# A change to a kernel

A Trainium2 kernel in raw Bass. Each change is traced through the code before it is run; then its result is given, and at the end why.

## The inputs

From the reference program:

~~~python
D_MODEL = 2048
BATCH = 1
SEQ = 512
DEPTH = 1
MEM_LEN = 256
HEAD_DIM = 128
N_CONV_GROUPS = 4
CONV_W = N_CONV_GROUPS * HEAD_DIM
CONV_K = 31
N_FOX_HEADS = 8
FOX_W = N_FOX_HEADS * HEAD_DIM
N_MEM_HEADS = 4
MEM_W = N_MEM_HEADS * HEAD_DIM
MIX_W = CONV_W + FOX_W + MEM_W
Q_BLOCK = 128
EPS = 1e-6
FORGET_BIAS_INIT = 2.0
SPLITS = (
    CONV_W,
    2 * CONV_W,
    3 * CONV_W,
    3 * CONV_W + FOX_W,
    3 * CONV_W + 2 * FOX_W,
    3 * CONV_W + 3 * FOX_W,
    3 * CONV_W + 3 * FOX_W + N_FOX_HEADS,
    3 * CONV_W + 4 * FOX_W + N_FOX_HEADS,
    3 * CONV_W + 4 * FOX_W + N_FOX_HEADS + MEM_W,
)
D_IN = 3 * CONV_W + 4 * FOX_W + N_FOX_HEADS + 2 * MEM_W
CHUNK = 64
MIX_WIDTH = D_MODEL
ATT_WIDTH = MIX_WIDTH // 2
HG_WIDTH = MIX_WIDTH - ATT_WIDTH
ATT_HEAD_DIM = 128
ATT_HEADS = ATT_WIDTH // ATT_HEAD_DIM
ATT_LEFT_CHUNKS = 8
ATT_BAND = ATT_LEFT_CHUNKS + 1
MAX_REL = 128
HG_EXPAND = 128
HG_HEADS = HG_WIDTH // HG_EXPAND
HG_KDIM = HG_EXPAND
def setup_inputs(seed=0):
    out = dict(first_inputs(seed))
    for name, value in second_inputs(seed + 1).items():
        if name != "x":
            out[name + "_2"] = value
    return out
def setup_inputs(seed=0):
    import zlib
    import numpy as np
    out = dict(_drawn_inputs(seed))
    spreads = {}
    factors = {'norm_g': 2.717,
     'mem_norm_g': 8.0,
     'b_f': 52.144,
     'conv_b': 7.751,
     'conv_ln_g': 5.496,
     'conv_ln_b': 8.0,
     'b_ada_2': 5.746,
     'q_norm_g_2': 8.0,
     'k_norm_g_2': 8.0,
     'rel_bias_2': 2.972,
     'lower_bounds_2': 2.842}
    for name, (base, spread) in spreads.items():
        noise = np.random.default_rng([zlib.crc32(name.encode()), seed]).standard_normal(out[name].shape)
        drawn = base * np.exp(spread * noise) if base else spread * noise
        out[name] = __import__('jax').numpy.asarray(drawn.astype(out[name].dtype))
    for name, factor in factors.items():
        out[name] = (out[name] * factor).astype(out[name].dtype)
    return out
~~~

## The kernel

This version passes the check below. Parts that the changes do not touch are left out, as marked.

~~~python
from contextlib import ExitStack
import concourse.bass as bass
from concourse import mybir
ALU = mybir.AluOpType
ACT = mybir.ActivationFunctionType
AX_X = mybir.AxisListType.X
F32 = mybir.dt.float32
F32R = mybir.dt.float32r
BF16 = mybir.dt.bfloat16
U16 = mybir.dt.uint16
P = 128
D = 2048
KT = D // P
S = 512
QT = S // P
MEM = 256
MT = MEM // P
CHUNK = 64
HCHUNK = P
NCH = S // HCHUNK
HALVES = (64, 32, 16, 8, 4, 2, 1)
NLEV = len(HALVES) + 1
# ... lines 23 to 27 left out
NATT = 8
# ... lines 29 to 38 left out
NEG = -1e30
# ... lines 40 to 73 left out
class Count:
    def __init__(self, sem, **per):
        self.sem, self.base, self.per = sem, {}, {}
        n = 0
        for name, (iters, _) in PHASES.items():
            self.base[name], self.per[name] = n, per.get(name, 0)
            n += iters * per.get(name, 0)
    def at(self, phase, i, k):
        return self.per[phase] * i + (1 + self.base[phase] + k)
class Order:
    def __init__(self, eng, sem):
        self.eng, self.sem, self.n = eng, sem, 0
    def step(self, ins):
        self.n += 1
        ins.then_inc(self.sem, 1)
    def settle(self):
        if self.n:
            self.eng.wait_ge(self.sem, self.n)
# ... lines 92 to 97 left out
def build(nc, wt, ada, bias, xT, memT, pw, cols_d, consts_d, starts_d, masks_d, spill, c_row, cum_rows, out):
    ctx = ExitStack()
    with ctx:
        def sb(name, shape, dt=F32, stack=ctx):
            return stack.enter_context(nc.sbuf_tensor(name, shape, dt))
        def sem(name):
            return ctx.enter_context(nc.semaphore(name))
# ... lines 105 to 110 left out
        raw = sb("raw", [P, 2, D])
        w_hi = sb("w_hi", [P, 2, D], F32R)
# ... lines 113 to 120 stand in the diff
        whole = sb("whole", [P, 4])
# ... lines 122 to 124 left out
        r1c = sb("r1c", [P, QT])
        stat = sb("stat", [P, 6, QT])
        ssq_a = sb("ssq_a", [P, S])
# ... lines 128 to 135 stand in the diff
        one_c, eps_c = col("one"), col("eps")
        mkv = sb("mkv", [P, 2, NMEMH, MEM])
# ... lines 138 to 142 left out
        mem_total, mem_norm = ssq_b[:, 0:MEM], ssq_b[:, MEM:2 * MEM]
# ... lines 144 to 152 left out
        second = ExitStack()
# ... lines 154 to 159 stand in the diff
        hq, hk, stage2 = hqk[:, 0, :], hqk[:, 1, :], hqk
        hb = sb("hb", [P, S], F32, third)
        heb = sb("heb", [P, S], F32, third)
        hqd = sb("hqd", [P, S], F32, third)
        hkd = sb("hkd", [P, S], F32, third)
        hz = sb("hz", [P, 2, S], F32, third)
        hd = sb("hd", [P, 2, S], F32, third)
        hvT = sb("hvT", [P, S], F32, third)
# ... lines 168 to 173 stand in the diff
        ps_p = ctx.enter_context(nc.psum_tensor("ps_p", [P, 2, S], F32))
        ps_s = ctx.enter_context(nc.psum_tensor("ps_s", [P, 2, S], F32))
        ps_t = ctx.enter_context(nc.psum_tensor("ps_t", [P, 2, S], F32))
        ps_o = ctx.enter_context(nc.psum_tensor("ps_o", [P, S], F32))
        ps_x = ctx.enter_context(nc.psum_tensor("ps_x", [P, S], F32))
        s_const = sem("s_const")
        s_cols = sem("s_cols")
        s_mem = [sem(f"s_mem{n}") for n in range(4)]
        s_first = [sem(f"s_first{n}") for n in range(4)]
        s_early = [sem(f"s_early{n}") for n in range(4)]
        first_hi = sem("first_hi")
        first_split = sem("first_split")
        quad_done = sem("quad_done")
        s_x = [sem(f"s_x{n}") for n in range(4)]
        s_raw = [sem("s_raw0"), sem("s_raw1")]
# ... lines 189 to 196 left out
        evac = [sem("evac0"), sem("evac1")]
        mem_split = sem("mem_split")
        moving = sem("moving")
        moving_hi = sem("moving_hi")
# ... lines 201 to 226 left out
        side_full = Count(sem("side_full"), xnorm=1, msum=1, mem=1, cums=1, fox=1, gate=2,
                     norm2=1, att=3, hg=3)
        side_free = Count(sem("side_free"), xnorm=1, msum=1, mem=1, cums=1, fox=1, gate=2,
                     norm2=1, att=3, hg=3)
        side_in = Count(sem("side_in"), xnorm=2, cums=1, gate=2, att=2, hg=1)
# ... lines 232 to 247 left out
        norm2_tiles = Count(sem("norm2_tiles"), norm2=16)
# ... lines 249 to 254 stand in the diff
        decay_exp = Count(sem("decay_exp"), hg=1)
        level_diff = Count(sem("level_diff"), hg=NLEV)
        level_exps = Count(sem("level_exps"), hg=NLEV)
        query_ready = Count(sem("query_ready"), hg=1)
        level_in = Count(sem("level_in"), hg=NLEV)
# ... lines 260 to 267 left out
        credited = [w_hi_done, w_split, proj_done, *evac, moving, moving_hi] + [
            c.sem for c in (
                qk_ready, scores_full, scores_free, max_ready, exp_done, probs_ready, probsT_full,
# ... lines 271 to 277 stand in the diff
        CAUSAL_T = [0, 512, 896, 1152]
# ... lines 279 to 288 left out
        def slot(phase, j):
            return (TILE0[phase] + j) % 2
        def loop(eng, phase, body, peel=0, head=0, order=None):
            n = PHASES[phase][0]
            def once(i):
                if order is not None:
                    order.again()
                body(i)
                if order is not None:
                    order.settle()
            if order is not None:
                order.settle()
            for i in range(head):
                once(i)
            if n - peel - head > 1:
                with eng.Fori(head, n - peel) as i:
                    once(i)
            else:
                peel = n - head
            for i in range(n - peel, n):
                once(i)
# ... lines 310 to 327 stand in the diff
                    return
                sp.wait_ge(w_split, t + ahead)
                s = (TILE0[phase] + j + ahead) % 2
                sp.dma_start(raw[:, s, :], wt[t + ahead]).then_inc(s_raw[s], 16)
# ... lines 332 to 380 left out
                sp.wait_ge(bias_used.sem, bias_used.at("att", i, 0))
# ... lines 382 to 390 left out
            sp.wait_ge(query_decayed.sem, query_decayed.at("hg", 7, 1))
# ... lines 392 to 404 left out
        def _(pe):
            mm = pe.matmul
            def project(phase, i, j, hi=act_hi, lo=act_lo, n=S, order=range(KT), hooks=None, use=None):
                s = slot(phase, j)
                pe.wait_ge(w_split, tile_no(phase, i, j) + 2)
                pe.wait_ge(evac[s], half(phase, i, j) + 1)
                for at, k in enumerate(order):
                    if use == "y":
                        pe.wait_ge(moving, 1 + KT + at + 1)
                    elif use == "h":
                        pe.wait_ge(h_odd, at // 2 + 1) if at % 2 else pe.wait_ge(moving, 1 + 2 * KT + at // 2 + 1)
                    elif use == "y2":
                        pe.wait_ge(moving, 1 + 2 * KT + KT // 2 + at + 1)
                    wh, wl = w_hi[:, s, k * P:(k + 1) * P], w_lo[:, s, k * P:(k + 1) * P]
                    o = ps_p[:, s, 0:n]
                    mm(o, wh, hi[:, k, 0:n], start=at == 0, stop=False)
                    mm(o, wh, lo[:, k, 0:n], start=False, stop=False)
                    last = mm(o, wl, hi[:, k, 0:n], start=False, stop=at == KT - 1)
                    if at == KT - 1:
                        last.then_inc(proj_done, 1)
                    if hooks and at in hooks:
                        hooks[at]()
            def side(phase, i, k, body):
                pe.wait_ge(side_free.sem, side_free.at(phase, i, k))
                body().then_inc(side_full.sem, 1)
            def turn_value(phase, i, k, src, n):
                def body():
                    pe.wait_ge(value_ready.sem, value_ready.at(phase, i, 1))
                    for t in range(n):
                        last = pe.transpose(ps_x[:, t * P:(t + 1) * P], src[:, t * P:(t + 1) * P], ident)
                    return last
                side(phase, i, k, body)
            pe.wait_ge(s_cols, 16)
            def mem_sum():
                pe.wait_ge(s_const, 32)
                pe.wait_ge(mem_added, KT)
                pe.wait_ge(mem_split, KT)
                return mm(ps_x[:, 0:MEM], ones, mem_total, start=True, stop=True)
            def x_sum():
                pe.wait_ge(s_const, 32)
                pe.wait_ge(side_in.sem, side_in.at("xnorm", 0, 2))
                mm(ps_x[:, :], ones, ssq_a[:, :], start=True, stop=False)
                return mm(ps_x[:, :], ones, r1[:, :], start=False, stop=True)
            def quad():
# ... lines 449 to 468 left out
# ... lines 469 to 490 stand in the diff
                pe.wait_ge(probsT_ready.sem, probsT_ready.at(phase, i, max(j - 1, 0)))
                for t in range(j, QT):
# ... lines 493 to 538 left out
            side("cums", 0, 0, c_columns)
            def fox(i):
# ... lines 541 to 550 stand in the diff
# ... lines 551 to 554 left out
            def channel_sum(k):
                def body():
                    pe.wait_ge(side_in.sem, side_in.at("gate", 0, k + 1))
# ... lines 558 to 579 left out
            def both_sums():
# ... lines 581 to 584 left out
                mm(ps_o[:, :], ones, wk[:, 3, :], start=False, stop=True)
                return mm(ps_x[:, :], ones, wk[:, 1, :], start=False, stop=True)
            side("norm2", 0, 0, both_sums)
# ... lines 588 to 599 stand in the diff
# ... lines 600 to 603 left out
            def hg(i):
                def level(n):
                    def body():
                        pe.wait_ge(scores_free.sem, scores_free.at("hg", i, max(n - 1, 0)))
                        if n:
                            pe.wait_ge(level_in.sem, level_in.at("hg", i, n + 1))
                            left = right = hz[:, (n - 1) % 2, :]
                        else:
                            pe.wait_ge(query_ready.sem, query_ready.at("hg", i, 1))
                            left, right = hk, hq
                        for t in range(QT):
                            c = slice(t * P, (t + 1) * P)
                            moving, o = (right[:, c], ps_s[:, 0, c]) if n == 0 else (
                                right_halves(right[:, c], HALVES[n - 1]),
                                blocks(ps_s[:, n % 2, t * P // 2:(t + 1) * P // 2], HALVES[n - 1]))
                            last = mm(o, left[:, c], moving, start=True, stop=True, skip_group_check=True)
                        last.then_inc(scores_full.sem, 1)
                    return body
                def turn_keys():
                    pe.wait_ge(level_in.sem, level_in.at("hg", i, 1))
# ... lines 624 to 627 left out
                    pe.wait_ge(side_free.sem, side_free.at("hg", i, 2))
                    pe.wait_ge(states_ready.sem, states_ready.at("hg", i, 0))
# ... lines 630 to 634 left out
                def within():
                    pe.wait_ge(heads_done.sem, heads_done.at("hg", i, 0))
                    pe.wait_ge(scores_masked.sem, scores_masked.at("hg", i, 1))
                    for t in range(QT):
                        mm(ps_o[:, t * P:(t + 1) * P], hvn[:, t, :], hA[:, t, :], start=t == 0, stop=False,
                           skip_group_check=True)
                def across():
                    pe.wait_ge(query_decayed.sem, query_decayed.at("hg", i, 1))
                    pe.wait_ge(states_ready.sem, states_ready.at("hg", i, 1))
                    for n in range(1, NCH):
                        c = slice(n * HCHUNK, (n + 1) * HCHUNK)
# ... lines 646 to 659 stand in the diff
# ... lines 660 to 662 left out
            def split(phase, i, j, ahead=1):
                t = tile_no(phase, i, j) + ahead
                if isinstance(t, int) and t >= NTILES:
                    return
                s = (TILE0[phase] + j + ahead) % 2
                act.wait_ge(s_raw[s], 16 * (half(phase, i, j + ahead) + 1))
                act.wait_ge(proj_done, t if not isinstance(t, int) else max(t, 1))
                fn(w_hi[:, s, :], raw[:, s, :], ACT.Copy).then_inc(w_hi_done, 1)
            def rows(dst, src, width, tmp):
                o.step(fn(tmp, src, ACT.Ln, scale=1.0 / width, bias=eps_c))
                o.settle()
                return fn(dst, tmp, ACT.Exp, scale=-0.5)
# ... lines 675 to 683 left out
            def sigmoid(phase, i, j, k, src, dst):
                if src is None:
                    act.wait_ge(proj_done, tile_no(phase, i, j) + 2)
                    src = ps_p[:, slot(phase, j), :]
                else:
                    act.wait_ge(gate_in.sem, gate_in.at(phase, i, k))
                softplus(dst, src).then_inc(gate_soft.sem, 1)
                act.wait_ge(gate_log.sem, gate_log.at(phase, i, k))
                fn(dst, dst, ACT.Exp).then_inc(gate_sig.sem, 1)
            act.wait_ge(s_cols, 16)
            def x_hi(g):
                for k in range(4 * g, 4 * g + 4):
                    if g == 0:
                        act.wait_ge(s_first[k], 16)
                        c = slice(k * S, (k + 1) * S)
                        fn(w_hi[:, 0, c], raw[:, 0, c], ACT.Copy).then_inc(first_hi, 1)
# ... lines 700 to 708 left out
            def mem_highs(g):
                act.wait_ge(s_mem[g], 16)
                for k in range(4 * g, 4 * g + 4):
                    fn(mem_hi[:, k, :], mem_raw[:, k, :], ACT.Identity, scale=col("mem_norm_g", k)).then_inc(mem_high, 1)
# ... lines 713 to 718 left out
# ... lines 719 to 734 stand in the diff
            loop(act, "conv", conv, head=2, order=o)
# ... lines 736 to 745 stand in the diff
            act.dma_start(cum_rows, cT[0:NFOX, :]).then_inc(s_cum_rows, 16)
            act.wait_ge(c_ready, 1)
# ... lines 748 to 758 stand in the diff
            act.wait_ge(proj_done, tile_no("mem", 3, 1) + 2)
# ... lines 760 to 762 left out
            act.dma_start(c_all[:, :], c_row.rearrange("p k -> (p k)").unsqueeze(0).broadcast_to([P, D])).then_inc(
# ... lines 764 to 767 left out
            def memh(i):
# ... lines 769 to 773 left out
                for t in range(QT):
                    e = fn(tp[:, 0, t * MEM:(t + 1) * MEM], ps_s[:, t // 2, t % 2 * MEM:(t % 2 + 1) * MEM], ACT.Exp,
                           bias=stat[:, 1, t:t + 1], accum_out=stat[:, 2, t:t + 1])
# ... lines 777 to 802 left out
            def value_out(phase, i, j, dst):
                act.wait_ge(proj_done, tile_no(phase, i, j) + 2)
                o.step(fn(dst, ps_p[:, slot(phase, j), :], ACT.Copy))
                o.settle()
                act.sem_inc(evac[slot(phase, j)], 1)
                act.sem_inc(value_ready.sem, 1)
# ... lines 809 to 816 left out
                    exps("fox", i, t, tp[:, 0, :])
# ... lines 818 to 859 left out
            act.wait_ge(heads_done.sem, heads_done.at("fox", 7, 1))
# ... lines 861 to 887 left out
            for k in range(KT):
                act.wait_ge(norm2_tiles.sem, norm2_tiles.at("norm2", 0, k + 1))
                h = h_ring[k % 2][k // 2 % 2]
                if k % 2 == 0:
                    fn(act_hi[:, k, :], h, ACT.Identity, bias=mod[:, k:k + 1]).then_inc(moving_hi, 1)
                else:
                    o.step(fn(h, h, ACT.Identity, bias=mod[:, k:k + 1]))
                    o.settle()
                    fn(act_hi[:, k, :], h, ACT.Copy).then_inc(h_full, 1)
            def att(i):
                def norm(j):
# ... lines 899 to 905 stand in the diff
                    o.settle()
                    act.sem_inc(side_free.sem, 1)
                    fn(wk[:, 1, :], wk[:, 1, :], ACT.Exp, scale=-0.5).then_inc(rms_rows.sem, 1)
# ... lines 909 to 916 left out
                    exps("att", i, t, tp2[:, 0, :])
                value_out("att", i, 2, qkv2[:, 2, :])
                split("att", i, 3)
                exps("att", i, 3, tp2[:, 0, :])
# ... lines 921 to 925 left out
            def hg(i):
                split("hg", i, 0)
                act.wait_ge(proj_done, tile_no("hg", i, 0) + 2)
                softplus(wk[:, 1, :], ps_p[:, slot("hg", 0), :]).then_inc(gate_soft.sem, 1)
                split("hg", i, 1)
                act.wait_ge(gate_log.sem, gate_log.at("hg", i, 1))
                act.wait_ge(level_in.sem, level_in.at("hg", i, 0))
                act.wait_ge(scores_full.sem, scores_full.at("hg", i, 0))
# ... lines 934 to 936 left out
                fn(hd[:, 0, :], wk[:, 0, :], ACT.Ln, scale=hcol[:, 1, bass.ds(i, 1)],
                   bias=hcol[:, 2, bass.ds(i, 1)]).then_inc(forget_log.sem, 1)
                act.wait_ge(decay_ready.sem, decay_ready.at("hg", i, 1))
                fn(heb[:, :], hb[:, :], ACT.Exp).then_inc(decay_exp.sem, 1)
                def level_exp(n):
                    act.wait_ge(level_diff.sem, level_diff.at("hg", i, n + 1))
# ... lines 943 to 949 left out
                sigmoid("hg", i, 1, 2, None, wk[:, 3, :])
                split("hg", i, 2)
# ... lines 952 to 963 stand in the diff
                o.settle()
                act.sem_inc(side_free.sem, 1)
                fn(ssq_a[:, :], ssq_a[:, :], ACT.Exp, scale=-0.5).then_inc(rms_rows.sem, 1)
# ... lines 967 to 970 left out
                    act.wait_ge(heads_done.sem, heads_done.at("hg", 7, 1))
                elif k == 0:
                    act.wait_ge(heads_done.sem, heads_done.at("hg", 7, 0))
# ... lines 974 to 979 left out
        def _(dve):
            o = Order(dve, own["dve"])
            tt, ts, stt = dve.tensor_tensor, dve.tensor_scalar, dve.scalar_tensor_tensor
            def do(ins):
                o.step(ins)
                o.settle()
            def split(phase, i, j, ahead=1):
                t = tile_no(phase, i, j) + ahead
                if isinstance(t, int) and t >= NTILES:
                    return
                s = (TILE0[phase] + j + ahead) % 2
                dve.wait_ge(w_hi_done, t + 2)
                tt(w_lo[:, s, :], raw[:, s, :], w_hi[:, s, :].bitcast(F32), ALU.subtract).then_inc(w_split, 1)
            def log_sigmoid(phase, i, j, k, dst):
                dve.wait_ge(gate_soft.sem, gate_soft.at(phase, i, k))
                stt(dst, ps_p[:, slot(phase, j), :], 0.0, dst, ALU.min, ALU.subtract).then_inc(gate_log.sem, 1)
                dve.wait_ge(gate_sig.sem, gate_sig.at(phase, i, k))
            dve.wait_ge(s_cols, 16)
            def x_lo(g):
                for k in range(4 * g, 4 * g + 4):
# ... lines 1000 to 1028 left out
            def mem_lows(g):
                for k in range(4 * g, 4 * g + 4):
                    dve.wait_ge(mem_high, k + 1)
                    dve.wait_ge(mem_sq, k + 1)
                    stt(mem_lo[:, k, :], mem_raw[:, k, :], col("mem_norm_g", k), mem_hi[:, k, :].bitcast(F32), ALU.mult,
                        ALU.subtract).then_inc(mem_split, 1)
# ... lines 1035 to 1039 left out
            x_sums(1)
# ... lines 1041 to 1048 stand in the diff
            l0, l1 = col("lower_bounds_2", 0, 8), col("lower_bounds_2", 8, 8)
            do(tt(hcol[:, 0, :], l0, l1, ALU.max))
            do(tt(hcol[:, 3, :], l0, hcol[:, 0, :], ALU.subtract))
            tt(hcol[:, 4, :], l1, hcol[:, 0, :], ALU.subtract).then_inc(conv_in, 1)
            banks = (ps_s[:, 0, :], ps_s[:, 1, :], ps_t[:, 0, :], ps_t[:, 1, :])
            dve.wait_ge(side_free.sem, side_free.at("xnorm", 0, 1))
            for n in range(2):
# ... lines 1056 to 1058 left out
                do(tt(upad[:, n, TAPS - 1:TAPS - 1 + S], banks[2 * n + 1], r1[:, :], ALU.mult))
# ... lines 1060 to 1068 stand in the diff
                dve.sem_inc(evac[s0], 1)
                log_sigmoid_z("conv", i, 1, wk[:, 1, :], wk[:, 0, :])
# ... lines 1071 to 1073 left out
                dve.wait_ge(proj_done, tile_no("conv", i, 1) + 2)
# ... lines 1075 to 1090 left out
            s = slot("flog", 0)
            dve.wait_ge(proj_done, tile_no("flog", 0, 0) + 2)
# ... lines 1093 to 1098 stand in the diff
            dve.wait_ge(gate_soft.sem, gate_soft.at("flog", 0, 1))
# ... lines 1100 to 1102 left out
            dve.tensor_tensor_scan(cT[0:NFOX, :], wk[0:NFOX, 3, :], wk[0:NFOX, 2, :], 0.0, ALU.mult,
                                   ALU.add).then_inc(side_in.sem, 1)
            dve.wait_ge(gate_soft.sem, gate_soft.at("flog", 0, 2))
# ... lines 1106 to 1113 stand in the diff
                    dve.wait_ge(side_free.sem, side_free.at("msum", 0, 1))
                dve.wait_ge(side_full.sem, side_full.at("mem", i, 0))
# ... lines 1116 to 1122 stand in the diff
                dve.sem_inc(evac[s1], 1)
            loop(dve, "mem", mem, head=1, order=o)
# ... lines 1125 to 1168 left out
            def soft_in(phase, i, t, add):
                dve.wait_ge(scores_full.sem, scores_full.at(phase, i, t + 1))
                pr = (tp if phase == "fox" else tp2)[:, 0, :]
# ... lines 1172 to 1177 stand in the diff
                dve.wait_ge(exp_done.sem, exp_done.at(phase, i, t + 1))
# ... lines 1179 to 1211 left out
                dve.wait_ge(proj_done, tile_no("fox", i, 0) + 2)
                do(stt(qkv[:, 0, :], ps_p[:, slot("fox", 0), :], SCALE, r1[:, :], ALU.mult, ALU.mult))
                dve.sem_inc(evac[slot("fox", 0)], 1)
# ... lines 1215 to 1218 left out
                dve.wait_ge(proj_done, tile_no("fox", i, 1) + 2)
                do(tt(qkv[:, 1, :], ps_p[:, slot("fox", 1), :], r1[:, :], ALU.mult))
                dve.sem_inc(evac[slot("fox", 1)], 1)
# ... lines 1222 to 1234 left out
                dve.wait_ge(heads_full.sem, heads_full.at("fox", i, 1))
# ... lines 1236 to 1329 left out
            for k in range(KT):
# ... lines 1331 to 1334 left out
                if k % 2:
# ... lines 1336 to 1341 stand in the diff
                    s = slot("att", j)
                    do(stt(qkv2[:, j, :], ps_p[:, s, :], gcol, wk[:, 1, :], ALU.mult, ALU.mult))
                    dve.sem_inc(evac[s], 1)
                    if j:
                        dve.sem_inc(qk_ready.sem, 1)
                def add_bias(t, e):
                    w = P * (t + 1)
                    n = min(w, 2 * P)
                    if w > n:
# ... lines 1351 to 1358 stand in the diff
                for t in range(3):
# ... lines 1360 to 1364 left out
                dve.wait_ge(max_ready.sem, max_ready.at("att", i, 4))
# ... lines 1366 to 1369 left out
                dve.wait_ge(heads_full.sem, heads_full.at("att", i, 1))
# ... lines 1371 to 1376 left out
            def hg(i):
                s = slot("hg", 0)
                split("hg", i, 0)
                dve.wait_ge(gate_soft.sem, gate_soft.at("hg", i, 1))
# ... lines 1381 to 1386 left out
                dve.wait_ge(gate_sig.sem, gate_sig.at("hg", i, 1))
                do(ts(hk, hk, hcol[:, 1, bass.ds(i, 1)], None, ALU.mult))
                dve.wait_ge(forget_log.sem, forget_log.at("hg", i, 1))
                dve.tensor_tensor_scan(hb[:, :], starts[:, :], hd[:, 0, :], 0.0, ALU.mult, ALU.add).then_inc(decay_ready.sem, 1)
                dve.wait_ge(decay_ready.sem, decay_ready.at("hg", i, 1))
# ... lines 1392 to 1394 left out
                        dve.wait_ge(level_in.sem, level_in.at("hg", i, n - 1))
# ... lines 1396 to 1406 left out
                def masked(n):
                    dve.wait_ge(scores_full.sem, scores_full.at("hg", i, n + 1))
                    o.note()
                    o.settle()
                    a, mask, b = hA[:, :, :], levels[:, n:n + 1, :], ps_s[:, 0, :].rearrange("p (t n) -> p t n", t=QT)
                    if n:
                        h = HALVES[n - 1]
                        a, mask = right_halves(a, h), right_halves(mask, h)
                        b = ps_s[:, n % 2, 0:S // 2].rearrange("p (t b n) -> p t b n", t=QT, n=h)
                    dve.copy_predicated(a, mask.broadcast_to(list(a.shape)), b).then_inc(scores_free.sem, 1)
                    dve.wait_ge(scores_free.sem, scores_free.at("hg", i, n + 1))
# ... lines 1418 to 1430 stand in the diff
                for n in range(1, NCH - 1):
                    if n == 1:
                        dve.wait_ge(kv_full.sem, kv_full.at("hg", i, 2))
                    last = n * HCHUNK + HCHUNK - 1
# ... lines 1435 to 1440 stand in the diff
                tt(Y[:, 8 + i, :], wk[:, 2, :], wk[:, 3, :], ALU.mult).then_inc(heads_done.sem, 1)
                dve.wait_ge(heads_done.sem, heads_done.at("hg", i, 1))
# ... lines 1443 to 1448 left out
            def out2(i):
                for j in range(2):
# ... lines 1451 to 1460 left out
                    dve.sem_inc(evac[s], 1)
                    dve.sem_inc(s_out, 1)
            loop(dve, "out2", out2, peel=1, order=o)
        @block.gpsimd
        def _(pool):
            o = Order(pool, own["pool"])
            tt = pool.tensor_tensor
            pool.wait_ge(s_cols, 16)
            for k in range(0, KT, 2):
                pool.wait_ge(sqs, k + 1)
# ... lines 1471 to 1475 left out
                ins.then_inc(sq_x if k < KT - 2 else side_in.sem, 1)
# ... lines 1477 to 1506 left out
                    pool.wait_ge(level_exps.sem, level_exps.at("hg", i, n + 1))
                    if n == 0:
                        pool.wait_ge(side_full.sem, side_full.at("hg", i, 0))
# ... lines 1510 to 1512 left out
                        pool.wait_ge(query_ready.sem, query_ready.at("hg", i, 1))
# ... lines 1514 to 1516 left out
                        pool.wait_ge(scores_full.sem, scores_full.at("hg", i, n - 1))
# ... lines 1518 to 1523 left out
                pool.wait_ge(decay_exp.sem, decay_exp.at("hg", i, 1))
                pool.wait_ge(heads_full.sem, heads_full.at("hg", i, 0))
                tt(hqd[:, :], hq[:, :], heb[:, :], ALU.mult).then_inc(query_decayed.sem, 1)
            loop(pool, "hg", hg, order=o)
            pool.wait_ge(level_in.sem, level_in.at("hg", 7, NLEV))
# ... lines 1529 to 1534 left out
def kernel(**inputs):
# ... lines 1536 to 1542 left out
    CW, FW = NCONV * P, NFOX * P
# ... lines 1544 to 1552 left out
    AW = NATT * P
    second = [t + h * P for h in range(NATT) for t in (0, AW, 2 * AW, 3 * AW)]
    second += [t + h * P for h in range(NHG) for t in (5 * AW, 4 * AW, 6 * AW, 7 * AW)]
    quad = np.stack([w1[:, c:c + P].reshape(4, 4, P, P).transpose(0, 2, 1, 3) for c in (CW, 0, CW + P, P)], axis=3)
    quad = quad.reshape(4, P, D)
# ... lines 1558 to 1582 left out
    consts = np.zeros((P, CONSTS), np.float32)
    consts[:, 0:P] = 1.0
# ... lines 1585 to 1603 stand in the diff
# ... lines 1604 to 1625 left out
~~~

## The check

Each version is built for the chip and then run in the instruction-level simulator with its race detector on. The run must end, and the outputs must be finite and agree with the reference within bounds. A version can fail by a data race, a semaphore race, a deadlock, NaN or inf, wrong values, a read of memory that it has not written, or a refusal by the build. The simulator fills memory that was never written with NaN and refuses most reads of bytes that still belong to an earlier tile.

## Change 1, to the kernel above

~~~diff
--- before.py
+++ after.py
@@ -113,8 +113,8 @@
         w_lo = sb("w_lo", [P, 2, D], F32R)
         cols = sb("cols", [P, NCOLS])
         consts = sb("consts", [P, CONSTS])
-        masks = sb("masks", [P, 3 + NLEV, P], BF16)
-        levels = masks[:, 3:3 + NLEV, :].bitcast(U16)
+        masks = sb("masks", [P, 1 + NLEV, P], BF16)
+        levels = masks[:, 1:1 + NLEV, :].bitcast(U16)
         mod = sb("mod", [P, 48])
         c_act = sb("c_act", [P, KT])
         halves = sb("halves", [P, 8])
@@ -128,8 +128,9 @@
         ssq_b = sb("ssq_b", [P, S])
         r1 = sb("r1", [P, S])
         wk = sb("wk", [P, 4, S])
+        ones_r = sb("ones_r", [P, P], F32R)
         ones, ident = consts[:, 0:P], consts[:, P:2 * P]
-        eye_b, causal_b, chunk_b = masks[:, 0, :], masks[:, 1, :], masks[:, 2, :]
+        causal_b = masks[:, 0, :]
         def col(name, k=0, n=1):
             return cols[:, COLS[name][0] + k:COLS[name][0] + k + n]
         h_ring = ((wk[:, 0, :], ssq_a[:, :]), (wk[:, 1, :], wk[:, 3, :]))
@@ -154,6 +155,8 @@
         qkv2 = sb("qkv2", [P, 4, S], F32, second)
         tp2 = sb("tp2", [P, 2, 1280], F32, second)
         bt = sb("bt", [P, 2 * P + 1], F32, second)
+        sq2_hi = sb("sq2_hi", [P, S], F32R, second)
+        sq2_lo = sb("sq2_lo", [P, S], F32R, second)
         second.close()
         third = ExitStack()
         hqk = sb("hqk", [P, 2, S], F32, third)
@@ -168,6 +171,8 @@
         hvn = sb("hvn", [P, QT, P], F32, third)
         hkn = sb("hkn", [P, QT, P], F32, third)
         hA = sb("hA", [P, QT, P], F32, third)
+        sq3_hi = sb("sq3_hi", [P, S], F32R, third)
+        sq3_lo = sb("sq3_lo", [P, S], F32R, third)
         hS = sb("hS", [P, NCH - 1, P], F32, third)
         starts = sb("starts", [P, S], F32, third)
         third.close()
@@ -249,6 +254,7 @@
         norm2_rows = Count(sem("norm2_rows"), norm2=3)
         norm2_mean = Count(sem("norm2_mean"), norm2=1)
         rms_rows = Count(sem("rms_rows"), att=2, hg=1)
+        squares_hi = Count(sem("squares_hi"), att=2, hg=1)
         bias_used = Count(sem("bias_used"), att=1)
         forget_log = Count(sem("forget_log"), hg=1)
         decay_ready = Count(sem("decay_ready"), hg=1)
@@ -271,7 +277,7 @@
                 probsT_ready, value_ready, heads_full, heads_done, gate_in, gate_soft, gate_log, gate_sig,
                 side_full, side_free, side_in, ln_ready, ln_soft, ln_log, ln_sig, pw_in, pw_full,
                 pw_done, squares_ready, squares_added, residual_tile, norm2_tiles, norm2_rows,
-                norm2_mean, rms_rows, bias_used, forget_log, decay_ready, decay_exp, level_diff,
+                norm2_mean, rms_rows, squares_hi, bias_used, forget_log, decay_ready, decay_exp, level_diff,
                 level_exps, query_ready, level_in, query_decayed, scores_masked, kv_full, states_ready)]
         own = {n: sem(f"own_{n}") for n in ("act", "dve", "pool")}
         CAUSAL = [128 * i * (i + 1) // 2 for i in range(QT)]
@@ -310,18 +316,18 @@
         block = ctx.enter_context(nc.Block())
         @block.sync
         def _(sp):
-            for c in credited:
-                sp.sem_inc(c, 1)
             sp.dma_start(cols[:, :], cols_d).then_inc(s_cols, 16)
-            for n in range(2):
-                sp.sem_inc(evac[n], 2)
-            sp.sem_inc(s_raw[0], 16)
             for k in range(4):
                 c = slice(k * S, (k + 1) * S)
                 sp.dma_start(raw[:, 0, c], wt[0][:, c]).then_inc(s_first[k], 16)
                 sp.dma_start(Y[:, k, :], xT[:, k, :]).then_inc(s_early[k], 16)
             sp.dma_start(raw[:, 1, :], wt[1]).then_inc(s_raw[1], 16)
             sp.dma_start(Y[:, 4:8, :], xT[:, 4:8, :]).then_inc(s_x[1], 16)
+            for c in credited:
+                sp.sem_inc(c, 1)
+            for n in range(2):
+                sp.sem_inc(evac[n], 2)
+            sp.sem_inc(s_raw[0], 16)
             def load(phase, i, j, ahead=3):
                 t = tile_no(phase, i, j)
                 if isinstance(t, int) and t + ahead >= NTILES:
@@ -469,22 +475,21 @@
             def mem(i):
                 project("mem", i, 0, mem_hi, mem_lo, MEM)
                 project("mem", i, 1, mem_hi, mem_lo, MEM, hooks={15: lambda: turn_value("mem", i, 0, wk[:, 3, :], MT)})
-            def sum_rows(src, phase, i, k):
+            def sum_rows(hi, lo, phase, i, k):
                 def body():
                     pe.wait_ge(side_in.sem, side_in.at(phase, i, k + 1))
-                    return mm(ps_x[:, :], ones, src, start=True, stop=True)
+                    mm(ps_x[:, :], ones_r[:, :], hi, start=True, stop=False)
+                    return mm(ps_x[:, :], ones_r[:, :], lo, start=False, stop=True)
                 return body
             quad()
             loop(pe, "conv", lambda i: [project("conv", i, j) for j in range(2)])
             project("flog", 0, 0, hooks={8: lambda: side("msum", 0, 0, mem_sum)})
             loop(pe, "mem", mem, head=1)
-            def scores(phase, i, t, q, k, mask):
+            def scores(phase, i, t, q, k):
                 pe.wait_ge(qk_ready.sem, qk_ready.at(phase, i, 1))
                 pe.wait_ge(scores_free.sem, scores_free.at(phase, i, max(t - 1, 0)))
                 w = P * (t + 1)
-                mm(ps_s[:, t % 2, 0:w], q[:, t * P:(t + 1) * P], k[:, 0:w], start=True, stop=False,
-                   skip_group_check=True)
-                mm(ps_s[:, t % 2, w - P:w], eye_b, mask, start=False, stop=True,
+                mm(ps_s[:, t % 2, 0:w], q[:, t * P:(t + 1) * P], k[:, 0:w], start=True, stop=True,
                    skip_group_check=True).then_inc(scores_full.sem, 1)
             def turn_probs(phase, i, j, pr):
                 pe.wait_ge(probs_ready.sem, probs_ready.at(phase, i, 1))
@@ -541,10 +546,10 @@
                 q, k, v = qkv[:, 0, :], qkv[:, 1, :], qkv[:, 2, :]
                 project("fox", i, 0)
                 project("fox", i, 1)
-                project("fox", i, 2, hooks={7: lambda: scores("fox", i, 0, q, k, causal_b),
-                                            8: lambda: scores("fox", i, 1, q, k, causal_b),
-                                            10: lambda: scores("fox", i, 2, q, k, causal_b),
-                                            13: lambda: scores("fox", i, 3, q, k, causal_b)})
+                project("fox", i, 2, hooks={7: lambda: scores("fox", i, 0, q, k),
+                                            8: lambda: scores("fox", i, 1, q, k),
+                                            10: lambda: scores("fox", i, 2, q, k),
+                                            13: lambda: scores("fox", i, 3, q, k)})
                 project("fox", i, 3, hooks={4: lambda: turn_value("fox", i, 0, v, QT),
                                             8: lambda: turn_probs("fox", i, 0, tp[:, 0, :]),
                                             9: lambda: turn_probs("fox", i, 1, tp[:, 0, :]),
@@ -588,12 +593,12 @@
             def att(i):
                 q, k, v = qkv2[:, 0, :], qkv2[:, 1, :], qkv2[:, 2, :]
                 project("att", i, 0, use="h")
-                project("att", i, 1, hooks={4: lambda: side("att", i, 0, sum_rows(wk[:, 0, :], "att", i, 0))})
-                project("att", i, 2, hooks={4: lambda: side("att", i, 1, sum_rows(wk[:, 0, :], "att", i, 1)),
-                                            10: lambda: scores("att", i, 0, q, k, chunk_b),
-                                            11: lambda: scores("att", i, 1, q, k, chunk_b),
-                                            14: lambda: scores("att", i, 2, q, k, chunk_b)})
-                project("att", i, 3, hooks={1: lambda: scores("att", i, 3, q, k, chunk_b),
+                project("att", i, 1, hooks={4: lambda: side("att", i, 0, sum_rows(sq2_hi[:, :], sq2_lo[:, :], "att", i, 0))})
+                project("att", i, 2, hooks={4: lambda: side("att", i, 1, sum_rows(sq2_hi[:, :], sq2_lo[:, :], "att", i, 1)),
+                                            10: lambda: scores("att", i, 0, q, k),
+                                            11: lambda: scores("att", i, 1, q, k),
+                                            14: lambda: scores("att", i, 2, q, k)})
+                project("att", i, 3, hooks={1: lambda: scores("att", i, 3, q, k),
                                             4: lambda: turn_value("att", i, 2, v, QT),
                                             12: lambda: turn_probs("att", i, 0, tp2[:, 0, :]),
                                             13: lambda: turn_probs("att", i, 1, tp2[:, 0, :]),
@@ -646,14 +651,16 @@
                         last = mm(ps_o[:, c], hS[:, n - 1, :], hqd[:, c], start=False, stop=n == NCH - 1,
                                   skip_group_check=True)
                     last.then_inc(heads_full.sem, 1)
-                project("hg", i, 0)
+                def out_sum():
+                    side("hg", i, -1, sum_rows(sq3_hi[:, :], sq3_lo[:, :], "hg", i, -1))
+                project("hg", i, 0, hooks=None if isinstance(i, int) and i == 0 else {2: out_sum})
                 project("hg", i, 1, hooks={15: lambda: side("hg", i, 0, turn_keys)})
-                project("hg", i, 2, hooks={8: level(0), 9: level(1), 11: level(2), 13: level(3), 15: level(4)})
-                project("hg", i, 3, hooks={0: level(5), 2: level(6), 4: level(7),
-                                           5: lambda: turn_value("hg", i, 1, hvT[:, :], QT),
-                                           7: chunk_states, 10: within, 12: across})
-                side("hg", i, 2, sum_rows(wk[:, 0, :], "hg", i, 0))
-            loop(pe, "hg", hg)
+                project("hg", i, 2, hooks={10: level(0), 12: level(1), 14: level(2)})
+                project("hg", i, 3, hooks={0: level(3), 2: level(4), 4: level(5), 6: level(6), 8: level(7),
+                                           9: lambda: turn_value("hg", i, 1, hvT[:, :], QT),
+                                           11: chunk_states, 13: within, 15: across})
+            loop(pe, "hg", hg, head=1)
+            side("hg", 8, -1, sum_rows(sq3_hi[:, :], sq3_lo[:, :], "hg", 8, -1))
             loop(pe, "out2", lambda i: [project("out2", i, j, use="y2") for j in range(2)])
         @block.scalar
         def _(act):
@@ -719,16 +726,19 @@
             split("quad", 0, 1)
             x_hi(3)
             x_squares(2)
+            split("quad", 0, 2)
             x_squares(3)
-            split("quad", 0, 2)
             split("quad", 0, 3)
+            mem_highs(0)
             act.wait_ge(side_full.sem, side_full.at("xnorm", 0, 1))
             rows(r1[:, :], ps_x[:, :], D, wk[:, 3, :]).then_inc(side_free.sem, 1)
-            for n in range(2):
-                sigmoid("quad", 0, n, n + 1, wk[:, 1, :], wk[:, 0, :])
-                mem_highs(n)
+            sigmoid("quad", 0, 0, 1, wk[:, 1, :], wk[:, 0, :])
+            split("conv", 0, 0)
+            sigmoid("quad", 0, 1, 2, wk[:, 1, :], wk[:, 0, :])
+            mem_highs(1)
             def conv(i):
-                split("conv", i, 0)
+                if i:
+                    split("conv", i, 0)
                 sigmoid("conv", i, 0, 1, wk[:, 1, :], wk[:, 0, :])
                 split("conv", i, 1)
                 mem_highs(2 + i)
@@ -736,10 +746,14 @@
             o.settle()
             o.again()
             split("flog", 0, 0)
+            split("mem", 0, 0)
             act.wait_ge(gate_in.sem, gate_in.at("flog", 0, 1))
             softplus(wk[0:NFOX, 1, :], wk[0:NFOX, 0, :]).then_inc(gate_soft.sem, 1)
             act.sem_inc(gate_sig.sem, 1)
             softplus(c_act[:, :], col("c_2", 0, KT)).then_inc(gate_soft.sem, 1)
+            split("mem", 0, 1)
+            act.wait_ge(side_full.sem, side_full.at("msum", 0, 1))
+            rows(mem_norm, ps_x[:, 0:MEM], D, mem_total).then_inc(side_free.sem, 1)
             act.wait_ge(gate_log.sem, gate_log.at("flog", 0, 2))
             fn(c_act[:, :], c_act[:, :], ACT.Exp).then_inc(gate_sig.sem, 1)
             act.wait_ge(side_in.sem, side_in.at("cums", 0, 1))
@@ -748,11 +762,10 @@
             act.dma_start(c_row, c_act[:, :]).then_inc(s_c_row, 16)
             act.wait_ge(conv_in, 1)
             fn(hcol[:, 3:5, :], hcol[:, 3:5, :], ACT.Exp).then_inc(lb_exp, 1)
-            act.wait_ge(side_full.sem, side_full.at("msum", 0, 1))
-            rows(mem_norm, ps_x[:, 0:MEM], D, mem_total).then_inc(side_free.sem, 1)
             def mem(i):
-                split("mem", i, 0)
-                split("mem", i, 1)
+                if not isinstance(i, int):
+                    split("mem", i, 0)
+                    split("mem", i, 1)
                 act.wait_ge(side_full.sem, side_full.at("mem", i, 1))
                 fn(mkv[:, 1, i, :], ps_x[:, 0:MEM], ACT.Copy).then_inc(side_free.sem, 1)
             loop(act, "mem", mem, head=1)
@@ -899,7 +912,9 @@
                     act.wait_ge(proj_done, tile_no("att", i, j) + 2)
                     if j == 0:
                         act.wait_ge(heads_done.sem, heads_done.at("att", i, 0))
-                    fn(wk[:, 0, :], ps_p[:, slot("att", j), :], ACT.Square).then_inc(side_in.sem, 1)
+                    o.step(fn(wk[:, 0, :], ps_p[:, slot("att", j), :], ACT.Square))
+                    o.settle()
+                    fn(sq2_hi[:, :], wk[:, 0, :], ACT.Copy).then_inc(squares_hi.sem, 1)
                 def norm_rows(j):
                     act.wait_ge(side_full.sem, side_full.at("att", i, j + 1))
                     o.step(fn(wk[:, 1, :], ps_x[:, :], ACT.Ln, scale=1.0 / P, bias=eps_c))
@@ -952,12 +967,15 @@
                 act.wait_ge(side_full.sem, side_full.at("hg", i, 1))
                 fn(hkn[:, :, :].rearrange("p t d -> p (t d)"), ps_x[:, :], ACT.Copy).then_inc(side_free.sem, 1)
                 for n in range(3, NLEV):
+                    if n == NLEV - 2:
+                        value_out("hg", i, 2, hvT[:, :])
                     level_exp(n)
-                value_out("hg", i, 2, hvT[:, :])
                 split("hg", i, 3)
                 value_turned("hg", i, 2, hvn[:, :, :].rearrange("p t d -> p (t d)"))
                 act.wait_ge(heads_full.sem, heads_full.at("hg", i, 1))
-                fn(wk[:, 0, :], ps_o[:, :], ACT.Square).then_inc(side_in.sem, 1)
+                o.step(fn(wk[:, 0, :], ps_o[:, :], ACT.Square))
+                o.settle()
+                fn(sq3_hi[:, :], wk[:, 0, :], ACT.Copy).then_inc(squares_hi.sem, 1)
                 sigmoid("hg", i, 3, 3, None, wk[:, 2, :])
                 act.wait_ge(side_full.sem, side_full.at("hg", i, 3))
                 o.step(fn(ssq_a[:, :], ps_x[:, :], ACT.Ln, scale=1.0 / P, bias=eps_c))
@@ -1041,8 +1059,8 @@
             split("quad", 0, 1)
             x_lo(3)
             x_sums(2)
+            split("quad", 0, 2)
             x_sums(3)
-            split("quad", 0, 2)
             split("quad", 0, 3)
             do(dve.memset(upad[:, :, 0:TAPS - 1], 0.0))
             dve.wait_ge(s_const, 32)
@@ -1060,9 +1078,12 @@
                 log_sigmoid_z("quad", 0, n + 1, wk[:, 1, :], wk[:, 0, :])
                 u = upad[:, n, TAPS - 1:TAPS - 1 + S]
                 do(tt(u, u, wk[:, 0, :], ALU.mult))
+                if n == 0:
+                    split("conv", 0, 0)
             def conv(i):
                 s0, s1 = slot("conv", 0), slot("conv", 1)
-                split("conv", i, 0)
+                if i:
+                    split("conv", i, 0)
                 mem_lows(2 * i)
                 dve.wait_ge(proj_done, tile_no("conv", i, 0) + 2)
                 gate_z("conv", i, 1, ps_p[:, s0, :], wk[:, 1, :])
@@ -1093,6 +1114,7 @@
             z8, b_f = wk[0:NFOX, 0, :], cols[0:NFOX, COLS["b_f"][0]:COLS["b_f"][0] + 1]
             do(tt(z8, ps_p[0:NFOX, s, :], r1[0:NFOX, :], ALU.mult))
             dve.sem_inc(evac[s], 1)
+            split("mem", 0, 0)
             do(ts(z8, z8, b_f, None, ALU.add))
             dve.sem_inc(gate_in.sem, 1)
             do(ts(wk[0:NFOX, 2, :], z8, 0.0, None, ALU.min))
@@ -1106,8 +1128,10 @@
             stt(c_act[:, :], col("c_2", 0, KT), 0.0, c_act[:, :], ALU.min, ALU.subtract).then_inc(gate_log.sem, 1)
             dve.wait_ge(gate_sig.sem, gate_sig.at("flog", 0, 2))
             tt(c_act[:, :], c_act[:, :], col("c_2", 0, KT), ALU.mult).then_inc(c_ready, 1)
+            split("mem", 0, 1)
             def mem(i):
-                split("mem", i, 0)
+                if not isinstance(i, int):
+                    split("mem", i, 0)
                 s0, s1 = slot("mem", 0), slot("mem", 1)
                 dve.wait_ge(proj_done, tile_no("mem", i, 0) + 2)
                 if isinstance(i, int) and i == 0:
@@ -1116,7 +1140,8 @@
                 do(tt(wk[:, 3, 0:MEM], ps_p[:, s0, 0:MEM], mem_norm, ALU.mult))
                 dve.sem_inc(evac[s0], 1)
                 dve.sem_inc(value_ready.sem, 1)
-                split("mem", i, 1)
+                if not isinstance(i, int):
+                    split("mem", i, 1)
                 dve.wait_ge(proj_done, tile_no("mem", i, 1) + 2)
                 o.step(tt(mkv[:, 0, i, :], ps_p[:, s1, 0:MEM], mem_norm, ALU.mult))
                 o.settle()
@@ -1172,6 +1197,8 @@
                 e = pr[:, CAUSAL[t]:CAUSAL[t] + P * (t + 1)]
                 add(t, e).then_inc(scores_free.sem, 1)
                 dve.wait_ge(scores_free.sem, scores_free.at(phase, i, t + 1))
+                if phase == "fox":
+                    do(tt(e[:, P * t:P * (t + 1)], e[:, P * t:P * (t + 1)], causal_b, ALU.add))
                 do(dve.reduce_max(stat[:, 0, t:t + 1], e, AX_X))
                 ts(stat[:, 1, t:t + 1], stat[:, 0, t:t + 1], -1.0, None, ALU.mult).then_inc(max_ready.sem, 1)
             def soft_out(phase, i, t):
@@ -1336,6 +1363,9 @@
                     h_lo(k - 1)
             for j in range(2):
                 dve.wait_ge(s_store[j], 16 * 8)
+            def square_lo(phase, i, j, hi, lo):
+                dve.wait_ge(squares_hi.sem, squares_hi.at(phase, i, j + 1))
+                tt(lo, wk[:, 0, :], hi.bitcast(F32), ALU.subtract).then_inc(side_in.sem, 1)
             def att(i):
                 def normed(j, gcol):
                     dve.wait_ge(rms_rows.sem, rms_rows.at("att", i, j + 1))
@@ -1351,8 +1381,10 @@
                         o.step(ts(e[:, 0:w - n], ps_s[:, t % 2, 0:w - n], bt[:, 2 * P:2 * P + 1], None, ALU.add))
                     return tt(e[:, w - n:w], ps_s[:, t % 2, w - n:w], bt[:, 2 * P - n:2 * P], ALU.add)
                 split("att", i, 0)
+                square_lo("att", i, 0, sq2_hi[:, :], sq2_lo[:, :])
                 split("att", i, 1)
                 normed(0, hcol[:, 6, 0:1])
+                square_lo("att", i, 1, sq2_hi[:, :], sq2_lo[:, :])
                 split("att", i, 2)
                 normed(1, col("k_norm_g_2"))
                 dve.wait_ge(s_bias, 16 * i + 16)
@@ -1418,13 +1450,13 @@
                 masked(0)
                 for n in range(3, NLEV):
                     diff(n)
-                    if n == 4:
+                    if n == 3:
                         split("hg", i, 2)
                     masked(n - 2)
+                split("hg", i, 3)
                 masked(NLEV - 2)
                 masked(NLEV - 1)
                 dve.sem_inc(scores_masked.sem, 1)
-                split("hg", i, 3)
                 dve.wait_ge(decay_exp.sem, decay_exp.at("hg", i, 1))
                 dve.wait_ge(kv_full.sem, kv_full.at("hg", i, 1))
                 do(dve.tensor_copy(hS[:, 0, :], ps_t[:, 0, 0:P]))
@@ -1435,6 +1467,7 @@
                     do(stt(hS[:, n, :], hS[:, n - 1, :], heb[:, last:last + 1],
                            ps_t[:, n % 2, n // 2 * P:(n // 2 + 1) * P], ALU.mult, ALU.add))
                 dve.sem_inc(states_ready.sem, 1)
+                square_lo("hg", i, 0, sq3_hi[:, :], sq3_lo[:, :])
                 silu_gate("hg", i, 3, wk[:, 2, :], 3)
                 dve.wait_ge(rms_rows.sem, rms_rows.at("hg", i, 1))
                 do(stt(wk[:, 2, :], ps_o[:, :], col("hg_norm_g_2"), ssq_a[:, :], ALU.mult, ALU.mult))
@@ -1585,19 +1618,18 @@
     consts[:, P:2 * P] = np.eye(P)
     starts = np.zeros((P, S), np.float32)
     starts[:, :] = (np.arange(S) % HCHUNK != 0)[None, :]
-    masks = np.zeros((P, 3 + NLEV, P), np.float32)
-    masks[:, 0] = np.eye(P)
-    masks[:, 1] = np.where(n[None, :] > n[:, None], NEG, 0.0)
-    masks[:, 2] = np.where(n[None, :] // CHUNK > n[:, None] // CHUNK, NEG, 0.0)
-    masks[:, 3] = np.eye(P)
+    masks = np.zeros((P, 1 + NLEV, P), np.float32)
+    masks[:, 0] = np.where(n[None, :] > n[:, None], NEG, 0.0)
+    masks[:, 1] = np.eye(P)
     for m, h in enumerate(HALVES):
         s, t = n[:, None], n[None, :]
-        masks[:, m + 4] = (s // (2 * h) == t // (2 * h)) & (s % (2 * h) < h) & (t % (2 * h) >= h)
+        masks[:, m + 2] = (s // (2 * h) == t // (2 * h)) & (s % (2 * h) < h) & (t % (2 * h) >= h)
     masks = masks.astype(_mybir.dt.np(BF16))
     rel = a["rel_bias_2"][0]
     dist = P + n[:, None] - np.arange(2 * P)[None, :]
     bias = np.empty((NATT, P, 2 * P + 1), np.float32)
     bias[:, :, 0:2 * P] = rel[:, np.minimum(dist, P) + P]
+    bias[:, :, P:2 * P] = np.where(n[None, :] // CHUNK > n[:, None] // CHUNK, np.float32(NEG), bias[:, :, P:2 * P])
     bias[:, :, 2 * P] = rel[:, 2 * P][:, None]
     ada = a["w_ada_2"][0].reshape(KT, P, 48, P).transpose(2, 3, 1, 0).reshape(48, P, 2, ADA_PIECE)
     ada = ada.transpose(0, 2, 1, 3).reshape(-1, P, ADA_PIECE)
~~~

### Trace

**Step 1. The hunks in order.**
- `masks` shrinks from 3+NLEV=11 planes to 9; `levels` starts at plane 1; `eye_b` and `chunk_b` go.
- `ones_r` [128,128] F32R is declared.
- `sq2_hi/lo` join stage 2 and `sq3_hi/lo` stage 3; semaphore `squares_hi` is added (att=2, hg=1) and credited.
- SP issues its first DMAs before the credits.
- `sum_rows` takes hi/lo and multiplies by `ones_r` into `ps_x`.
- `scores` loses its mask matmul (`ps_s`).
- The hg sum moves into the next head's tile 0; hooks are shifted; `head=1` is set, with a final `side("hg", 8, -1, ...)`.
- ACT and DVE split orders change for quad, conv, flog and mem; `rows(mem_norm...)` moves earlier.
- ACT writes hi squares and DVE writes lo squares.
- DVE adds `causal_b` for fox; host masks and `bias` change.

**Step 2. Mask planes.** The host writes plane 0 causal, plane 1 eye, and planes `m + 2` for m=0..6, so 2..8. `levels[:, n:n+1]` for n=0 is the eye at plane 1, and for n=7 is plane 8. The shape is 1+8=9. The indices agree.

**Step 3. Does removing the mask matmul lose a group end or a mask?** The remaining matmul has `start=True, stop=True` and carries the `scores_full` increment. Fox adds the mask at `e[:, P*t:P*(t+1)]`: t=0 covers 0:128 and t=3 covers 384:512, the diagonal blocks. `add` writes `e` with `scores_free`, and the wait on that semaphore stands before the add; `do` settles before `reduce_max`. For att, `bias[:, :, P:2P]` holds NEG where the key chunk is later. `add_bias` uses `bt[:, 2P-n:2P]`, n=128 for t=0 and 256 after, so the diagonal block always receives columns P:2P. Both masks are kept.

**Step 4. Index of the moved hg sum.** `side_free.at("hg", i+1, -1)` is 3(i+1)+1+base-1 = 3i+3+base, equal to the old `at("hg", i, 2)`. `side_in.at("hg", i+1, 0)` is i+2+base, equal to the old `at("hg", i, 1)`. Head 0 has no hook, heads 1..7 consume sums 0..6, and the last call with 8 consumes sum 7. Eight sums match eight producers.

**Step 5. Can that move deadlock?** ACT waits `side_full.at("hg", i, 3)`, which PE gives at k=2 of tile (i+1, 0). PE needs `w_split` for that tile, which comes from `split("hg", i, 3)`. ACT issues its half before `value_turned`, and DVE its half before `masked(NLEV - 2)`, both ahead of the waits on the sum. The slot was released by `value_out("hg", i, 2, ...)`. DVE's `square_lo` follows the `states_ready` increment that `across` needs, so `heads_full`, `squares_hi`, `side_in` and the sum proceed in a chain without a cycle.

**Step 6. `squares_hi` and the square buffers.** For att head 0 the waits are 1+base+1 and 1+base+2; with one credit these need one and two copies. Head 7 gives 14+base+2 and 14+base+3. ACT settles the Square before the Copy that increments `squares_hi`, so DVE's read of `wk[:, 0, :]` is ordered. DVE then increments `side_in` from the subtract, so PE sees hi through the chain and lo directly. The act-side order between `norm(1)` and `norm_rows(0)` is in a left-out part. F32R outputs with `hi.bitcast(F32)` match the form of `w_lo`.

**Step 7. Who writes the stationary operand?** `sum_rows` now issues `mm(ps_x[:, :], ones_r[:, :], hi, start=True, stop=False)` and again with `lo`. The name `ones_r` stands in `ones_r = sb("ones_r", [P, P], F32R)` and in those two reads. The old `ones` is `consts[:, 0:P]`, filled by the constants DMA, a different allocation. Could a left-out line fill `ones_r`? The name did not exist before the change, so unchanged lines cannot refer to it, and all changed lines stand in the diff. Among the added ACT, DVE and SP lines the destinations are `sq2_hi/lo`, `sq3_hi/lo`, `wk`, `e`, `hvT`, `mem_norm`, `mem_total` and the moved splits and memory highs. None is `ones_r`. It is allocated in the main `ctx`, alongside the other whole-kernel buffers, not as a view of one.

**Step 8. When is it first read?** The first use is `project("att", 0, 1, hooks={4: ...})`, reached after `side_in` from the first `square_lo`. PE reads 128x128 values that nothing wrote, which the simulator holds as NaN. If that read were let through, every output of `ps_x` would be NaN, and through `Ln` and `Exp` it would scale q. No branch avoids this, and the schedule does not matter.

**Step 9. The moved credits.** Before, the loop over `credited` preceded the cols DMA, so each engine's `wait_ge(s_cols, 16)` ordered it after all of those credits. Now the credits follow, and PE, ACT, DVE and Pool can pass `s_cols` first. A late credit only makes a `wait_ge` stricter: for `w_split` at 2, to an engine that does not know the credit, either the credit plus split 0 or splits 0 and 1 satisfy it, and split 0 is in both. Data stays safe. For `side_full` at 2, PE first waits for the later-issued `side_free` credit, so that one is ordered. For `moving` and `w_hi_done`, whether a detector objects depends on left-out increment lines. It remains a possible semaphore race, not an established one.

**Step 10. Early splits.** ACT order is quad 1, 2, 3, conv 0 (i=0 skipped in the body), then flog, mem(0,0) and mem(0,1), with `mem` skipping them only for integer i. The loop has head=1, so i=0 is the only integer trip if peel is 0. DVE skips the same trips. `w_hi_done` and `w_split` counts stay in tile order. `rows(mem_norm...)` now precedes the `gate_log` wait for c; DVE reaches that log without waiting for `mem_norm`, and PE's msum hook sits in flog tile k=8. It closes.

**Step 11. Weighing.** The unwritten `ones_r` is certain on every schedule and is met at the first att head. The reordered credits are earlier in time but only possible as a reported fault. The forecast is a failure on a read of never-written SBUF by the `sum_rows` matmul, with NaN as its content.

Verdict before the run: it reads memory that it has not written, or goes out of bounds (chance of passing: 4 in 100).

### Result

The version failed with a semaphore race.

~~~text
SemaphoreRace: Activation (I-3340) increments semaphore 138:moving_hi from 2 to 3 and is not ordered after DVE (I-4322)'s wait for it >= 2, which can be met by SP (I-69) (incremented it to 2) and also by this update: on hardware the wait may pass after either.
~~~

## Trying a fix

Step 9 has it: SP's late credit (I-69) raises `moving_hi` to 2, while Activation (I-3340) raises it to 3 unordered after DVE's (I-4322) wait. Restoring `credited` before `s_cols` orders every credit. Steps 7 and 8 hold too: `ones_r` needs one settled DVE copy after `s_const`.

~~~diff
--- before.py
+++ after.py
@@ -317,4 +317,6 @@
         @block.sync
         def _(sp):
+            for c in credited:
+                sp.sem_inc(c, 1)
             sp.dma_start(cols[:, :], cols_d).then_inc(s_cols, 16)
             for k in range(4):
@@ -324,6 +326,4 @@
             sp.dma_start(raw[:, 1, :], wt[1]).then_inc(s_raw[1], 16)
             sp.dma_start(Y[:, 4:8, :], xT[:, 4:8, :]).then_inc(s_x[1], 16)
-            for c in credited:
-                sp.sem_inc(c, 1)
             for n in range(2):
                 sp.sem_inc(evac[n], 2)
@@ -1065,4 +1065,5 @@
             do(dve.memset(upad[:, :, 0:TAPS - 1], 0.0))
             dve.wait_ge(s_const, 32)
+            do(dve.tensor_copy(ones_r[:, :], ones))
             l0, l1 = col("lower_bounds_2", 0, 8), col("lower_bounds_2", 8, 8)
             do(tt(hcol[:, 0, :], l0, l1, ALU.max))
~~~

Every compute engine passes `s_cols` only after all `credited` increments, so none can stand in for an engine's own increment. `ones_r` is settled on DVE long before `square_lo` signals PE, and 1.0 is exact. The later `evac` and `s_raw` credits still precede SP's later weight loads. The remaining risk is a second fault hidden by the first: the new square buffers share space with other stages, whose guards are partly left out. Chance of passing: 71 in 100.

The patched version passed the check.

The run confirms the two edits together: the race is gone and no other fault appears; the patched version was not run on a chip. It tested neither edit alone, so the need for the `ones_r` copy rests on the code. The patch cures the race and gives up one part of the change, since the `credited` loop again precedes SP's first DMA. "Orders every credit" holds only for that loop: the extra `evac` increments and the one of `s_raw[0]` stay after the first DMAs, where the change put them. "`ones_r` needs one settled DVE copy" is too narrow: any copy of `ones` into `ones_r[:, :]` by ACT or DVE, ordered after `s_const` and before PE's first read, would do.

## Why change 1 failed

For a wait for at least a count, an increment that the wait did not count is safe when ordered after the wait, or after the increments that the wait counted. Activation's later increment was ordered after neither the wait nor SP's credit. Before the change, `s_cols` at 16 put every increment of the `credited` loop ahead of the compute engines' work.

On a chip this race looks harmless (not run). The count only grows, and a missing credit makes the wait stricter; either way of reaching 2 includes ACT's first increment. Only the checker objects to this pair.

The trace in hindsight. Step 9 found the moved credits and the lost `s_cols` ordering, and even named `moving`. It then left the race "possible", saying that the answer depends on left-out increment lines. It never named `moving_hi`, and for `w_hi_done` the increment and the wait in the two `split` functions are printed. Its own case, `w_split` at 2 met by "the credit plus split 0 or splits 0 and 1", has the shape of the pair in the message only for an engine that does not know the credit (here only SP, which issued the credit itself, waits for 2), and the run did not report that semaphore; the step showed that data stay safe and treated that as if it weakened the report. Printed lines made a report likely, though not certain: the DVE wait on `moving_hi` and any ACT increments of it before norm2 are in left-out parts.

Step 11 then ranked certainty above time and put `ones_r` first, though the credits act at kernel start and `ones_r` is first read in att.

Steps 7 and 8 named a second fault that the printed code supports. No run showed it: the first run stopped earlier, and the patched version already writes `ones_r`.

To carry over. When initial semaphore credits move past the signal that releases the other engines, check each credited wait for a second set of increments that reaches its value. This checker rejects an increment of that set that is ordered neither after the wait nor after the increments that the wait counted, even where a late credit is harmless to the data.
